# A change to a kernel

A Trainium2 kernel in raw Bass. Each change is traced through the code before it is run; then its result is given, and at the end why.

## The inputs

From the reference program:

~~~python
D_MODEL = 1024
BATCH = 1
SEQ = 512
DEPTH = 1
ATT_PATTERNS = ((128, 1), (512, 4), (2048, 16))
ATT_GROUPS = len(ATT_PATTERNS)
ATT_HEADS = 8
ATT_HEAD_DIM = 64
ATT_WIDTH = ATT_HEADS * ATT_HEAD_DIM
ATT_BLOCK = 128
RWKV_WIDTH = D_MODEL
RWKV_HEAD_DIM = 64
RWKV_HEADS = RWKV_WIDTH // RWKV_HEAD_DIM
DECAY_LORA = 64
AAA_LORA = 64
GATE_LORA = 160
D_FF = 2816
CONV_WIDTH = 3
N_BRANCHES = 2
ATT_IN = ATT_GROUPS * 3 * ATT_WIDTH
RWKV_IN = 3 * RWKV_WIDTH + DECAY_LORA + AAA_LORA + GATE_LORA
GATE_IN = N_BRANCHES * D_MODEL
N_IN = ATT_IN + RWKV_IN + GATE_IN
RMS_EPS = 1e-6
GN_EPS = 64e-5
CHUNK = 64
Q_BLOCK = 128
MLA_HEADS = 8
MLA_NOPE = 64
MLA_ROPE = 32
MLA_QK = MLA_NOPE + MLA_ROPE
MLA_V = 64
Q_LORA = 256
KV_LORA = 128
ROPE_BASE = 10000.0
CA_HEADS = 8
CA_HEAD_DIM = 64
LEFT_CHUNKS = 8
BAND = (LEFT_CHUNKS + 1) * CHUNK
MAX_REL = 256
MLA_WIDTH = MLA_HEADS * MLA_V
CA_WIDTH = CA_HEADS * CA_HEAD_DIM
N_GROUPS = 4
EXPERTS_PER_GROUP = 8
TOP_K = 2
EXPERT_FF = 256
def setup_inputs(seed=0):
    out = dict(first_inputs(seed))
    for name, value in second_inputs(seed + 1).items():
        if name != "x":
            out[name + "_2"] = value
    return out
def setup_inputs(seed=0):
    import zlib
    import numpy as np
    out = dict(_drawn_inputs(seed))
    spreads = {}
    factors = {'norm1_w': 2.967,
     'b_gate': 4.536,
     'w2': 7.34,
     'a0': 4.233,
     'k_k': 4.53,
     'k_a': 3.9,
     'lnx_w': 4.505,
     'lnx_b': 7.19,
     'conv_b': 3.769,
     'g_mix_2': 4.79,
     'g_q_2': 8.0,
     'g_kv_2': 8.0,
     'b_rg_2': 18.691,
     'b_re_2': 17.972,
     'g_final_2': 7.793,
     'g_ffn_2': 5.404}
    for name, (base, spread) in spreads.items():
        noise = np.random.default_rng([zlib.crc32(name.encode()), seed]).standard_normal(out[name].shape)
        drawn = base * np.exp(spread * noise) if base else spread * noise
        out[name] = __import__('jax').numpy.asarray(drawn.astype(out[name].dtype))
    for name, factor in factors.items():
        out[name] = (out[name] * factor).astype(out[name].dtype)
    return out
~~~

## The kernel

This version passes the check below. Parts that the changes do not touch are left out, as marked.

~~~python
from contextlib import ExitStack
import numpy as np
import concourse.bass as bass
from concourse import mybir
F32 = mybir.dt.float32
F32R = mybir.dt.float32r
I32 = mybir.dt.int32
ACT = mybir.ActivationFunctionType
ALU = mybir.AluOpType
AX = mybir.AxisListType
P = 128
T = 512
D = 1024
KT = D // P
R = 4
SLOT = 2048
# ... lines 17 to 22 left out
NEG = -1e30
SLOTS = 64
FF = 2816
# ... lines 26 to 32 stand in the diff
    COL_AT[_name] = NCOL
    NCOL += _n
def shape_constants():
    p = np.arange(P)[:, None]
    parts = []
    at = {}
    def add(name, a):
        at[name] = (sum(x.shape[1] for x in parts), a.shape[1])
        parts.append(np.ascontiguousarray(a, dtype=np.float32))
# ... lines 42 to 61 left out
    add("every4", np.where((back >= 0) & (back % 4 == 0), 0.0, NEG))
    add("every16", np.where((back >= 0) & (back % 16 == 0), 0.0, NEG))
    add("chunked", np.where(p // 64 >= w // 64 - 6, 0.0, NEG))
    add("before", p < np.arange(P)[None, :])
    add("slots", np.broadcast_to(np.arange(SLOTS)[None, :], (P, SLOTS)))
    add("rows", np.broadcast_to(SLOTS * np.arange(32)[None, :], (P, 32)))
# ... lines 68 to 81 stand in the diff
    PRODUCTS += [(f"y{_b}", "A")] + ([(f"x{_b}", "D")] if _b != LEVELS[-1] else []) + [(f"xT{_b}", "D")]
PRODUCTS += [("w1", "A"), ("sav", "A"), ("z", "A"), ("r", "D"), ("y0", "A"), ("g", "D"), ("h", "A")]
PNAMES = [n for n, _ in PRODUCTS]
# ... lines 85 to 90 left out
    if engine in PRODUCTS[i][1]:
# ... lines 92 to 95 left out
class Link:
    def __init__(self, eng, sem):
        self.eng, self.sem, self.n, self.off = eng, sem, 0, 0
# ... lines 99 to 102 left out
    def done(self, ins):
        self.eng.wait_ge(self.sem, self(ins))
def build(nc, a, stop=99):
    with ExitStack() as ctx:
# ... lines 107 to 110 left out
        def sem(name):
            return ctx.enter_context(nc.semaphore(name))
        ring = sb("ring", [P, R, SLOT])
        const = sb("const", [P, CONST_AT["near"][0]])
        cols = sb("cols", [P, NCOL])
        mod = sb("mod", [P, 48])[:, :]
        small = sb("small", [P, 160])
        hT = sb("hT", [P, KT, T])[:, :, :]
        arena = sb("arena", [P, 37888])
        ps = ctx.enter_context(nc.psum_tensor("ps", [P, 8, 512], F32))
        def area(at, *dims):
            n = int(np.prod(dims))
            v = arena[:, at:at + n]
            if len(dims) == 1:
                return v
            if len(dims) == 2:
                return v.rearrange("p (a b) -> p a b", b=dims[1])
            return v.rearrange("p (a b c) -> p a b c", b=dims[1], c=dims[2])
        def cst(name):
            o, n = CONST_AT[name]
            return const[:, o:o + n]
# ... lines 132 to 138 stand in the diff
        ST = area(12288, NCH, 8, C)
        BON = area(16384, 8, T)
# ... lines 141 to 152 left out
        xT = area(0, KT, T)
# ... lines 154 to 179 left out
        merged2, gate2 = area(6656, KT, T), area(4096, 2, T)
# ... lines 181 to 183 left out
        SG, MH = area(11264, 2, 2 * SLOTS), area(11520, 2, 2, SLOTS)
        YO = area(12288, 2, D)
# ... lines 186 to 192 stand in the diff
        SEL, F1, F2 = [area(15136 + 128 * i_, 4, 32) for i_ in range(3)]
        RK, RM = area(15520, 4, 32), area(15648, 4, 34)
# ... lines 195 to 198 left out
        EPSC, GNC, ZERO, ONE, ZSINK = [small[:, i:i + 1] for i in range(5)]
        NM, DEN, RD = small[:, 6:8], small[:, 8:10], small[:, 10:12]
        PK = small[:, 12:20].rearrange("p (a b) -> p a b", b=4)
        OMU, OKA, GAIN = small[:, 20:47], small[:, 48:56], small[:, 56:64]
        PLS = [small[:, 64:72], small[:, 72:80]]
        ZERO8 = small[:, 80:88]
        RSTD = sb("rstd", [P, T])[:, :]
        full = [sem(f"full{i}") for i in range(R)]
        half_done = sem("half_done")
        freed = {"A": sem("freed_by_act"), "D": sem("freed_by_dve")}
        act_link, dve_link, pool_link = sem("act_link"), sem("dve_link"), sem("pool_link")
# ... lines 210 to 216 stand in the diff
        emptA, emptD = sem("emptied_by_act"), sem("emptied_by_dve")
        chan, cum, decay, maskp = sem("chan_ready"), sem("cum_ready"), sem("decay_ready"), sem("masked_by_pool")
        stepped, state_ready = sem("stepped"), sem("state_ready")
        y_made, mean_made, var_made, g_made = sem("y_made"), sem("mean_made"), sem("var_made"), sem("g_made")
        y_added, centred, y_sq, y_root, y_final = [sem(n) for n in (
            "y_added", "centred", "y_squared", "y_rooted", "y_final")]
        gate_ready = sem("gate_ready")
        scored, masked, peaked, probbed, turned, turnedS, weighed, outed, oturned, oready, recipd = [sem(n) for n in (
            "scored", "masked", "peaked", "probbed", "turned", "turned_copied", "weighed", "outed",
# ... lines 226 to 232 stand in the diff
        routed, route_exp, h2_made, h2_ready, selected, ranked, counted, rounds_ready, indexed = [sem(n) for n in (
            "logits_made", "route_exp", "h2_made", "h2_ready", "selected", "ranked", "counted", "rounds_ready", "indexed")]
        gu_done, down_made, placed, gathered, xe_ready, silu_m, mhid = [sem(n) for n in (
            "gate_up_done", "down_made", "placed", "gathered", "tokens_ready", "moe_silu", "moe_hidden")]
        copied = {"A": sem("result_by_act"), "D": sem("result_by_dve")}
        y_stored = [sem("results_stored_even"), sem("results_stored_odd")]
        fetched = [sem(f"fetched{i}") for i in range(4)]
# ... lines 240 to 248 stand in the diff
            BEFORE[ph] = {"A": na, "D": nd}
            x_, y_ = HALVES.get(ph, (0, 0))
            na, nd = na + x_, nd + y_
        def full_value(m):
            up0, up1 = FIRST["up"], FIRST["up"] + 22
            ups = sum(1 for x in range(up0, min(m, up1 - 1) + 1) if x % R == m % R)
            return 16 * (m // R + 1 + ups)
        def drain_psum(pe, phase):
            for e in "AD":
                if BEFORE[phase][e]:
                    pe.wait_ge(freed[e], BEFORE[phase][e])
# ... lines 260 to 301 left out
        def _(sp):
            for src, dst in ((a["consts"][:, 0:CONST_AT["near"][0]], const[:]), (a["cols"], cols[:])):
                sp.dma_start(dst, src).then_inc(got_const, 16)
            xv = a["x"].rearrange("(k p) t -> p k t", p=P)
            n = [0]
            def load(src, parts=P):
                m = n[0]
                n[0] += 1
                if m >= R:
                    sp.wait_ge(half_done, 2 * (m - R) + 2)
                size = src.shape[1] * src.shape[2]
                dst = ring[0:parts, m % R, 0:size].rearrange("p (k c) -> p k c", c=src.shape[2])
# ... lines 314 to 335 stand in the diff
            load(wcols(a["w_in"], RW + 3072))
            load(wcols(a["w_in"], RW + 3328, 32))
            for q in range(4):
                for part in STREAMED:
                    load(wcols(a["w_in"], RW + part * D + q * 256))
            if stop < 2:
                return
            for g in range(4):
                load(wcols(a["w_in"], 7968 + D + g * 256))
                if g == 0:
                    sp.wait_ge(made, 8 * len(PRODUCTS))
                    sp.wait_ge(emptD, 4 * PER_QUAD["D"])
                    sp.wait_ge(emptA, 4 * PER_QUAD["A"])
                    sp.dma_start(G2[:, 0, :], a["g2"][0:128, :]).then_inc(got_g2, 16)
                    sp.dma_start(G2[0:32, 1, :], a["g2"][128:160, :]).then_inc(got_g2, 16)
# ... lines 351 to 366 stand in the diff
            if stop < 4:
                return
            for g in range(4):
                load(wcols(a["w_o"], g * 256))
                if g == 0:
                    sp.wait_ge(scored, len(units))
                    sp.dma_start(xT, xv).then_inc(got_x1, 16)
            upv = a["w_up"].rearrange("(k p) (g c) -> p g k c", p=P, g=2)
            first = n[0]
            def up_load(m, j):
                for g in range(2):
                    dst = ring[:, m % R, :].rearrange("p (g k c) -> p g k c", g=2, c=P)[:, g]
                    sp.dma_start(dst, upv[:, g, :, j]).then_inc(full[m % R], 8 * 2)
            with sp.Fori(0, 5) as i:
                for j in range(R):
                    m = first + j
                    sp.wait_ge(half_done, i * (2 * R) + (2 * (m - R) + 2))
                    up_load(m, bass.ds(i * (R * P) + j * P, P))
            for j in range(20, 22):
                m = first + j
                sp.wait_ge(half_done, 2 * (m - R) + 2)
                up_load(m, bass.ds(j * P, P))
            n[0] += 22
            dv = a["w_down"].rearrange("(k p) c -> p k c", p=P)
            for mm in range(4):
                for k0, k1 in ((0, 8), (8, 16), (16, 22)):
# ... lines 393 to 399 stand in the diff
            for c in range(6):
                load(wcols(a["w_in_2"], 416 + c * 256))
            for h in range(8):
                load(wcols(a["w_uq"], h * 256))
            for c in range(4):
                load(wcols(a["w_uk_2"], c * P, P))
# ... lines 406 to 418 left out
            first = n[0]
# ... lines 420 to 422 left out
            with sp.Fori(0, rounds) as r:
                with sp.Fori(0, 8) as i:
                    for j in range(4):
                        step = r * 32 + i * 4 + j
# ... lines 427 to 435 left out
        def _(pe):
            n = [0]
            def slot():
                m = n[0]
                n[0] += 1
                pe.wait_ge(full[m % R], full_value(m))
                return m
            def half(m, hf, bank, rhs, width=P, kts=KT, out=None, start=True, stop=True, inc=1, cols_=256, slot_=None):
                w = ring[:, m % R, 0:kts * cols_].rearrange("p (k c) -> p k c", c=cols_)
                dst = ps[0:width, bank, :] if out is None else out
# ... lines 446 to 448 left out
                mm.then_inc(half_done, inc)
            def wait_bank(phase, hh, who):
# ... lines 451 to 454 left out
            def norm_sum(k_norm):
                pe.wait_ge(squared, k_norm + 1)
# ... lines 457 to 495 stand in the diff
                return
            pe.wait_ge(normed, 1)
            drain_psum(pe, "lora")
# ... lines 499 to 532 left out
            for q in range(4):
                if q == 0:
                    drain_psum(pe, "rkv")
                for s in range(2):
                    j = 2 * q + s
                    def lora(A, B, j=j):
# ... lines 539 to 701 left out
            def attend(u0, us, parts_of, s_banks):
# ... lines 703 to 710 left out
                def turn(i):
                    n_ = parts_of(us[i], i)["tiles"]
                    pe.wait_ge(probbed, u0 + i + 1)
                    for t_ in range(n_):
                        if t_ % 4 == 0:
                            g = turn_n[0]
                            turn_n[0] += 1
                            if g >= 2:
                                pe.wait_ge(turnedS, g - 1)
                        mm = pe.transpose(ps[:, 4 + g % 2, t_ % 4 * P:t_ % 4 * P + P],
                                          prob[(u0 + i) % 2][:, t_ * P:t_ * P + P], ident)
                        if t_ % 4 == 3 or t_ == n_ - 1:
                            mm.then_inc(turned, 1)
# ... lines 724 to 770 left out
            first = n[0]
# ... lines 772 to 793 left out
            for mm_ in range(4):
                for part, kts in enumerate((8, 8, 6)):
# ... lines 796 to 800 left out
                    for hf in range(2):
                        hh = 2 * mm_ + hf
                        if hh >= 4 and part == 0:
                            pe.wait_ge(freed["D"], BEFORE["down"]["D"] + hh - 3)
# ... lines 805 to 809 left out
                                               start=(kt == 0 and i_ == 0), stop=(kt == FT - 1 and i_ == 2))
                        mm.then_inc(half_done, 1)
# ... lines 812 to 820 stand in the diff
            for t in range(7):
                m = slot()
# ... lines 823 to 906 left out
            first = n[0]
# ... lines 908 to 916 left out
            with pe.Fori(0, rounds) as r:
                with pe.Fori(0, 8) as i:
                    for j in range(4):
                        par = j % 2
                        step = r * 32 + i * 4 + j
# ... lines 922 to 946 left out
            for k in range(KT):
                if k >= 2:
                    pe.wait_ge(freed["D"], BEFORE["moe"]["D"] + k - 1)
# ... lines 950 to 954 left out
        def _(act):
            lk = Link(act, act_link)
            act.wait_ge(got_const, 32)
            def norm_squares(k_norm, src):
                act.activation(hT, src, ACT.Square).then_inc(squared, 1)
# ... lines 960 to 985 stand in the diff
            for i, (dst, rows) in enumerate(((LOW, P), (GLO, P), (GLO2, 32))):
                act.wait_ge(half_done, 2 * FIRST["lora"] + (1, 2, 4)[i])
                act.activation(dst[0:rows], ps[0:rows, i, :], ACT.Identity,
                               scale=OMU[0:rows, 24 + i:25 + i], bias=ZERO[0:rows]).then_inc(scaled, 1)
            act.wait_ge(freed["D"], BEFORE["lora"]["D"] + 1)
            act.activation(LOW[0:64], LOW[0:64], ACT.Tanh).then_inc(act_link, 1)
            act.wait_ge(freed["D"], BEFORE["lora"]["D"] + 3)
# ... lines 993 to 995 left out
            act.activation(ZSINK, ZERO, ACT.Copy).then_inc(lora_ready, 1)
# ... lines 997 to 999 left out
            def empty_copied(q, name, s, dst):
                made_wait(q, name, s)
                act.activation(dst, ps[:, product_bank(name, s), :], ACT.Copy).then_inc(emptA, 1)
            for q in range(4):
# ... lines 1004 to 1012 left out
                def scale_own(i):
# ... lines 1014 to 1016 left out
                    act.activation(tmp[hf][part], ps[:, (q * 6 + i) % 4, :], ACT.Identity,
                                   scale=OMU[:, o:o + 1], bias=ZERO).then_inc(scaled, 1)
# ... lines 1019 to 1067 left out
            def gates(phase, at):
                for g in range(4):
                    for hf in range(2):
                        i = 2 * g + hf
                        act.wait_ge(half_done, 2 * FIRST[phase] + 4 * g + hf + 1)
                        if i >= 2:
                            act.wait_ge(freed["D"], BEFORE[phase]["D"] + i - 1)
                        elif i == 0:
                            act.wait_ge(freed["D"], BEFORE[phase]["D"])
                        gb, bias = (gate, col("b_gate", at + i)) if at is not None else (gate2, ZERO)
                        act.activation(gb[:, i % 2, :], ps[:, i % 2, :], ACT.Sigmoid, bias=bias).then_inc(freed["A"], 1)
            act.wait_ge(y_final, 8)
            gates("rw_out", 8)
# ... lines 1081 to 1086 stand in the diff
            for i in range(6):
                act.wait_ge(half_done, 2 * FIRST["v"] + 2 * i + 1)
                act.activation(VT[:, 0:2, i * 256:i * 256 + 256], ps[:, 2 * i % 4, :].rearrange("p (a b) -> p a b", b=256),
                               ACT.Copy).then_inc(freed["A"], 1)
            turn_n = [0]
            def attend(u0, us, parts_of, prob, probT, OT):
                def exps(i):
# ... lines 1094 to 1096 left out
                    act.activation(prob[u % 2][:, 0:n_], prob[u % 2][:, 0:n_], ACT.Exp, scale=parts_of(us[i], i)["scale"],
                                   bias=NM[:, u % 2:u % 2 + 1], accum_out=DEN[:, u % 2:u % 2 + 1]).then_inc(probbed, 1)
# ... lines 1099 to 1150 left out
            def up_scale(jj, hb, cb):
                for g in range(2):
# ... lines 1153 to 1155 left out
                    act.activation(cvt[jj % 2][g], ps[:, (2 * jj + g) % 4, :], ACT.Identity,
                                   scale=up_col(2, g, jj, cb), bias=up_col(3, g, jj, cb)).then_inc(convd, 1)
# ... lines 1158 to 1175 left out
            for jj in range(18, 22):
                up_scale(jj, ident_[0], ident_[1])
                weights_high(jj + 2) if jj < 20 else down_weights_high(jj - 20)
# ... lines 1179 to 1194 stand in the diff
                act.wait_ge(half_done, 2 * FIRST[phase] + v)
                act.activation(dst, src, ACT.Copy).then_inc(freed["A"], 1)
# ... lines 1197 to 1205 left out
            act.wait_ge(freed["D"], BEFORE["in2"]["D"] + 1)
# ... lines 1207 to 1209 left out
            act.activation(LRT[:, 0, :], ps[:, 6, :], ACT.Sqrt, scale=1.0 / 256, bias=EPSC).then_inc(lat_root, 1)
# ... lines 1211 to 1244 left out
            with act.Fori(0, rounds) as r:
                with act.Fori(0, 8) as i:
                    for j in range(4):
                        par = j % 2
                        step = r * 32 + i * 4 + j
# ... lines 1250 to 1264 left out
        def _(pool):
# ... lines 1266 to 1268 left out
            for q in range(4):
                for li, b in enumerate(LEVELS):
                    for s in range(2):
                        dst = tmp[s][6 if li % 2 == 0 else 8]
# ... lines 1273 to 1277 left out
                        pool.tensor_tensor(chunks(dst), chunks(tmp[s][5]), rep(cst(f"level{b}"), NCH), ALU.mult).then_inc(maskp, 1)
            def weights_low(j, value):
                pool.wait_ge(w_high, value)
                slot_ = (FIRST["up"] + j) % R
                pool.tensor_tensor(W_LOW[:, slot_, :], ring[:, slot_, :], W_HIGH[:, j % 2, :].bitcast(F32), ALU.subtract).then_inc(w_low, 1)
# ... lines 1283 to 1287 left out
            for d in range(12):
                slot_, size = (FIRST["down"] + d) % R, (2048, 2048, 1536)[d % 3]
                pool.wait_ge(w_high, 22 + d + 1)
                pool.tensor_tensor(W_LOW[:, slot_, 0:size], ring[:, slot_, 0:size], W_HIGH[:, d % 2, 0:size].bitcast(F32),
# ... lines 1292 to 1299 stand in the diff
            pool.wait_ge(bias_row, 16)
            pool.tensor_copy(BROW[0:8, 0:255], BROW[0:8, 255:256].broadcast_to([8, 255])).then_inc(pool_link, 1)
# ... lines 1302 to 1304 left out
            pool.dma_start(BT, bass.AP(a["bias_scratch"].tensor, 127, [[639, P], [P * 640, 8], [1, T]])).then_inc(got_bias, 16)
            if stop < 6:
                return
            pool.wait_ge(half_done, 2 * FIRST["w_out2"])
            pool.wait_ge(freed["D"], BEFORE["w_out2"]["D"])
            pool.dma_start(WR[:, :, 0:4], a["w_rg_2"].rearrange("(k p) c -> p k c", p=P)).then_inc(got_router, 16)
            pool.dma_start(WR[:, :, 4:36], a["w_re_2"].rearrange("(k p) c -> p k c", p=P)).then_inc(got_router, 16)
            pool.dma_start(MCON, a["consts"][:, CONST_AT["before"][0]:NCONST]).then_inc(got_router, 16)
            pool.dma_start(BRT, a["b_router"].partition_broadcast(P)).then_inc(got_router, 16)
            pool.wait_ge(rounds_ready, 1)
            rounds = pool.value_load(NRD[0:1, 0:1].bitcast(I32), min_val=1, max_val=T // SLOTS)
            with pool.Fori(0, rounds) as r:
# ... lines 1317 to 1319 left out
                pool.tensor_tensor(SINK[:, 10:11], ZERO, ZERO, ALU.add).then_inc(round_held, 1)
                for tt in range(4):
                    for w in range(2):
                        pool.indirect_dma_start(GY[:, 2 * tt + w, :], None, a["y_scratch"],
                                                bass.IndirectOffsetOnAxis(ap=IDX[:, 2 * tt + w:2 * tt + w + 1], axis=0)).then_inc(fetched[tt], 16)
                pool.wait_ge(round_held, r + 1)
        @block.vector
        def _(dve):
            lk = Link(dve, dve_link)
            tt, ts, stt = dve.tensor_tensor, dve.tensor_scalar, dve.scalar_tensor_tensor
            lk(dve.memset(EPSC, EPS))
            lk(dve.memset(GNC, GN_EPS))
            dve.memset(ZERO, 0.0).then_inc(dve_link, 1)
            lk.n += 1
# ... lines 1334 to 1345 stand in the diff
                lk.done(dve.reciprocal(RSTD, RSTD))
                lk.done(tt(dst, src, rep(RSTD, KT), ALU.mult))
            def norm_apply(k_norm, src, g, shift, dst, scaled_=False):
                if not scaled_:
                    norm_scale(k_norm, src, dst)
                for k in range(KT):
                    if shift is None:
                        ins = ts(dst[:, k, :], dst[:, k, :], g[:, k:k + 1], None, ALU.mult)
                    else:
# ... lines 1355 to 1365 stand in the diff
            sc_n = 0
            def shift(dst, bank, mu, rows=P):
# ... lines 1368 to 1370 left out
                stt(dst[0:rows, 1:T], ps[0:rows, bank, 0:T - 1], mu[0:rows], dst[0:rows, 1:T],
# ... lines 1372 to 1377 left out
            def empty_masked(q, name, s, dst, mask):
                made_wait(q, name, s)
                tt(chunks(dst), chunks(ps[:, product_bank(name, s), :]), rep(mask, NCH), ALU.mult).then_inc(emptD, 1)
# ... lines 1381 to 1488 left out
            def gated(phase, first, gate, merged):
                for i in range(8):
                    g, hf = divmod(i, 2)
                    dve.wait_ge(half_done, 2 * FIRST[phase] + 4 * g + 2 + hf + 1)
                    dve.wait_ge(freed["A"], BEFORE[phase]["A"] + i + 1)
# ... lines 1494 to 1498 left out
            gated("rw_out", True, gate, merged)
            if stop < 3:
                return
            dve.wait_ge(freed["A"], BEFORE["qk"]["A"])
# ... lines 1503 to 1512 stand in the diff
                    pt = parts_of(us[i], i)
                    dve.wait_ge(scored, u + 1)
# ... lines 1515 to 1517 left out
                    for g, (_, _, bk, n_) in enumerate(pt["scores"]):
                        ins = dve.tensor_tensor_reduce(out=prob[u % 2][:, o:o + n_], in0=ps[:, bk, 0:n_], in1=pt["masks"][g],
                                                       scale=1.0, scalar=NEG, op0=ALU.add, op1=ALU.max,
                                                       accum_out=PK[:, u % 2, g:g + 1])
# ... lines 1522 to 1535 left out
                def outs(i):
# ... lines 1537 to 1542 left out
                    ts(otok[w % 2][:, pt["out"]], ps[:, 6 + u % 2, 0:64], RD[:, u % 2:u % 2 + 1], None, ALU.mult).then_inc(outed, 1)
# ... lines 1544 to 1552 left out
            attend(0, units, parts1, PROB1[0], PROB1[2])
            gated("at_out", False, gate, merged)
# ... lines 1555 to 1570 stand in the diff
            for k in range(KT):
                dve.wait_ge(h_high, k + 1)
                ins = tt(H_LOW[:, k, :], hT[:, k, :], H_HIGH[:, k, :].bitcast(F32), ALU.subtract)
            ins.then_inc(normed, 1)
            D0, H0 = BEFORE["up"]["D"], 2 * FIRST["up"]
            def up_slot(jj, cb, lbase):
                for g in range(2):
                    dst, bank = cvt[jj % 2][g], (2 * jj + g) % 4
                    dve.wait_ge(convd, 2 * cb(jj) + (g + 1) if isinstance(cb(jj), int) else cb(jj) * 2 + (g + 1))
                    stt(dst[:, 1:T], ps[:, bank, 0:T - 1], up_col(1, g, jj, cb), dst[:, 1:T], ALU.mult, ALU.add).then_inc(dve_link, 1)
                    dve.wait_ge(dve_link, lbase(g + 1))
                    stt(dst[:, 2:T], ps[:, bank, 0:T - 2], up_col(0, g, jj, cb), dst[:, 2:T], ALU.mult, ALU.add).then_inc(freed["D"], 1)
# ... lines 1583 to 1595 left out
            def up_col(tap, g, jj, cb):
                base = COL_AT["conv_w"] + tap * 44 + g * FT
                i = cb(jj)
                return cols[:, base + i:base + i + 1] if isinstance(i, int) else cols[:, bass.ds(i + base, 1)]
            l0 = lk.n
            for jj in range(2):
                up_slot(jj, lambda v: v, lambda v: l0 + 4 * jj + v)
            with dve.Fori(0, 5) as i:
# ... lines 1604 to 1618 stand in the diff
            C2 = float(np.float32(int((2 * np.pi - C1) * 2 ** 22) / 2 ** 22))
            C3 = float(2 * np.pi - C1 - C2)
            PI_ = float(np.nextafter(np.float32(np.pi), np.float32(0)))
            lk.done(dve.tensor_copy(ANG[:, 2, :], ANG[:, 3, :].bitcast(I32)))
            lk.done(ts(ANG[:, 2, :], ANG[:, 2, :], cst("freq"), None, ALU.mult))
# ... lines 1624 to 1646 left out
                dve.tensor_copy(dst, src).then_inc(freed["D"], 1)
# ... lines 1648 to 1665 left out
            for h in range(8):
                dve.wait_ge(half_done, 2 * FIRST["lat2"] + 2 * h + 2)
                tt(ROT[r, h % 2, :], ps[r, (2 * h + 1) % 4, :], SIN[r], ALU.mult).then_inc(freed["D"], 1)
                dve.wait_ge(freed["A"], BEFORE["lat2"]["A"] + h + 1)
                dve.wait_ge(freed["D"], BEFORE["lat2"]["D"] + h + 1)
                lk.done(tt(QA[r, h, :], QA[r, h, :], COS[r], ALU.mult))
                lk.done(tt(QA[r, h, :], QA[r, h, :], ROT[r, h % 2, :], ALU.add))
            for o in range(17, 24, 2):
                psum_out("lat2", KA[0:64, o - 16, :], ps[0:64, o % 4, :], o + 1)
            for o in (25, 27):
                c, hf = divmod(o - 24, 2)
                psum_out("lat2", VA[:, 2 * hf:2 * hf + 2, c * 256:c * 256 + 256], tok2(ps[:, o % 4, :]), o + 1)
            ts(ONE, ZERO, 1.0, None, ALU.add).then_inc(band_ready, 1)
            attend(32, units, parts_mla, PROB2[0], PROB2[2])
# ... lines 1680 to 1688 stand in the diff
            t4 = lambda v, k: v[:, 0:4 * k].rearrange("p (t k) -> p t k", k=k)
            lk.done(tt(RL, ps[:, 7, 0:144].rearrange("p (t c) -> p t c", c=36), rep(BRT, 4), ALU.add))
# ... lines 1691 to 1764 left out
            with dve.Fori(0, rounds) as r:
# ... lines 1766 to 1772 left out
                with dve.Fori(0, 8) as i:
                    for j in range(4):
                        par = j % 2
                        step = r * 32 + i * 4 + j
# ... lines 1777 to 1780 left out
                        dve.wait_ge(gu_done, step * 2 + 4)
                        dve.wait_ge(silu_m, step + 1)
                        tt(MH[:, par].rearrange("p f s -> p (f s)"), ps[:, 2 + par, 2 * SLOTS:4 * SLOTS], SG[:, par, :],
                           ALU.mult).then_inc(mhid, 1)
                        dve.wait_ge(down_made, step + 3)
                        dve.wait_ge(y_stored[par], r * 256 + i * 32 + (j // 2 * 16 + 16))
                        dve.tensor_copy(YO[0:SLOTS, par, 512:D], ps[0:SLOTS, 5 + 2 * par, :]).then_inc(copied["D"], 1)
                dve.wait_ge(placed, r * 32 + 34)
                ts(RM, RM, -float(SLOTS), None, ALU.add).then_inc(round_link, 1)
                dve.wait_ge(round_link, r * 5 + 5)
                for tt_ in range(4):
                    dve.wait_ge(fetched[tt_], r * 32 + 32)
                    stt(GX[:, tt_, :], GY[:, 2 * tt_, :], WGT_IN[:, 2 * tt_:2 * tt_ + 1], GX[:, tt_, :],
                        ALU.mult, ALU.add).then_inc(half_mixed, 1)
                    if tt_ >= 1:
                        mix_second(r, tt_ - 1)
# ... lines 1797 to 1803 stand in the diff
            dve.wait_ge(tail_link, 1)
            tt(hT, xT, rep(RSTD, KT), ALU.mult).then_inc(tail_link, 1)
            dve.wait_ge(tail_link, 2)
            for k in range(KT):
                ts(hT[:, k, :], hT[:, k, :], col("g_final_2", k), None, ALU.mult).then_inc(out_scaled, 1)
def kernel(**inputs):
# ... lines 1810 to 1813 left out
    arrays = layout({k: _np.asarray(v) for k, v in inputs.items()})
# ... lines 1815 to 1824 left out
def layout(x):
# ... lines 1826 to 1834 left out
    arrays = {"cols": np.ascontiguousarray(np.concatenate(parts, axis=1)), "consts": CONSTS,
# ... lines 1836 to 1840 left out
    arrays["w_uq"] = np.zeros((256, 8, 2, P), uq.dtype)
    arrays["w_uq"][:, :, 0, :96] = uq
    arrays["w_uq"][:, :, 1, :96] = uq[:, :, swap]
    arrays["w_uq"] = arrays["w_uq"].reshape(256, 2048)
    kvr = np.zeros((D, 3, P), uq.dtype)
    kvr[:, 0] = x["w_in_2"][0][:, 256:384]
# ... lines 1847 to 1853 stand in the diff
    arrays["b_router"] = np.ascontiguousarray(np.concatenate([x["b_rg_2"], x["b_re_2"]], axis=1))
    return arrays
~~~

## The check

Each version is built for the chip and then run in the instruction-level simulator with its race detector on. The run must end, and the outputs must be finite and agree with the reference within bounds. A version can fail by a data race, a semaphore race, a deadlock, NaN or inf, wrong values, a read of memory that it has not written, or a refusal by the build. The simulator fills memory that was never written with NaN and refuses most reads of bytes that still belong to an earlier tile.

## Change 1, to the kernel above

~~~diff
--- before.py
+++ after.py
@@ -26,7 +26,7 @@
 FT = FF // P
 COLS = [("b_ada", 48), ("norm1_w", 8), ("b_gate", 16), ("mu", 27), ("w0", 8), ("a0", 8), ("k_k", 8), ("k_a", 8),
         ("r_k", 8), ("lnx_w", 8), ("lnx_b", 8), ("norm2_w", 8), ("conv_w", 132), ("conv_b", 44), ("norm_f_w", 8),
-        ("c", 8), ("c_2", 8), ("b_ada_2", 48), ("g_mix_2", 8), ("g_q_2", 2), ("g_kv_2", 1), ("g_ffn_2", 8),
+        ("b_ada_2", 48), ("g_mix_2", 8), ("g_q_2", 2), ("g_kv_2", 1), ("g_ffn_2", 8),
         ("g_final_2", 8)]
 COL_AT, NCOL = {}, 0
 for _name, _n in COLS:
@@ -68,14 +68,16 @@
     return np.concatenate(parts, axis=1), at
 CONSTS, CONST_AT = shape_constants()
 NCONST = CONSTS.shape[1]
-PHASES = [("ada1", 24), ("lora", 2), ("rkv", 12), ("rw_out", 8), ("qk", 12), ("v", 6), ("at_out", 8), ("w_o", 4),
-          ("up", 22), ("down", 12), ("ada2", 24), ("in2", 9), ("lat2", 14), ("mla_out", 8), ("band_out", 8),
+PHASES = [("ada1", 8), ("lora", 2), ("rkv", 12), ("rw_out", 8), ("qk", 12), ("v", 6), ("at_out", 8), ("w_o", 4),
+          ("up", 22), ("down", 12), ("in2", 9), ("lat2", 14), ("mla_out", 8), ("band_out", 8),
           ("w_out2", 4), ("moe", 96)]
 FIRST, _n = {}, 0
 for _name, _k in PHASES:
     FIRST[_name] = _n
     _n += _k
 STREAMED = (1, 0, 2)
+ADA_TILES = 80
+ADA_STEPS = [range(ADA_TILES * i // 18, ADA_TILES * (i + 1) // 18) for i in range(18)]
 PRODUCTS = [("lora", "A"), ("ssq", "A"), ("bonus", "D"), ("tv", "A"), ("tat", "A"), ("tbh", "A"), ("tkh", "A"),
             ("ab", "D"), ("abT", "D"), ("akT", "D"), ("rbT", "D"), ("rkT", "D")]
 for _b in LEVELS:
@@ -132,7 +134,9 @@
         def col(name, i=0, n=1):
             return cols[:, COL_AT[name] + i:COL_AT[name] + i + n]
         ident, ones, headones, eye64 = cst("ident"), cst("ones"), cst("headones"), cst("eye64")
-        MROW = area(12288, 4, 256)
+        C_FIRST = area(0, D)
+        C_ROW, C2_ROW = area(29440, D), area(34816, D)
+        ADA_TILE = [area(at, D) for at in (35840, 36864)]
         x_in = area(20480, KT, T)
         RT, Y0 = area(0, 8, T), area(4096, 8, T)
         GT = area(8192, 8, NCH, C)
@@ -186,7 +190,7 @@
         WR, BRT = area(12288, KT, 36), area(12576, 36)
         RL = area(12672, 4, 36)
         rt_ = [area(12832 + 160 * i, 160) for i in range(12)]
-        C2S = small[:, 88:96]
+        mod2 = small[:, 96:144]
         rt_e = area(14880, 20)
         MCON = area(14912, 224)
         BEF, SLOT_NO, ROWS = MCON[:, 0:128], MCON[:, 128:192], MCON[:, 192:224]
@@ -210,7 +214,8 @@
         got_const, got_x, got_lora, got_g2, got_masks, got_x1 = [sem(n) for n in (
             "got_const", "got_x", "got_lora", "got_g2", "got_masks", "got_x1")]
         squared, summed, rooted, normed = sem("squared"), sem("summed"), sem("rooted"), sem("normed")
-        mod_ready, row_copied, mod_turned = sem("mod_ready"), sem("row_copied"), sem("mod_turned")
+        consts_made, got_c, got_c2, c2_ready = sem("consts_made"), sem("got_c"), sem("got_c2"), sem("c2_ready")
+        ada_full, ada_used = [sem("ada_even_loaded"), sem("ada_odd_loaded")], sem("ada_used")
         scaled = sem("scaled")
         lora_ready = sem("lora_ready")
         made = sem("made")
@@ -226,7 +231,7 @@
             "out_turned", "out_ready", "reciprocal_ready")]
         h_piece, h_high, w_high, w_low = [sem(n) for n in ("h_piece", "h_high_made", "weights_high_made", "weights_low_made")]
         convd, silud, hidd = sem("conv_scaled"), sem("silu_ready"), sem("hidden_ready")
-        silu_c, got_bias, got_pos, got_router = sem("silu_c"), sem("got_bias"), sem("got_positions"), sem("got_router")
+        got_bias, got_pos, got_router = sem("got_bias"), sem("got_positions"), sem("got_router")
         bias_row, bias_out = sem("bias_row"), sem("bias_out")
         lat_sq, lat_sum, lat_root, lat_ready = [sem("latent_" + n) for n in ("squared", "summed", "rooted", "ready")]
         angled, rotated, band_ready = sem("angled"), sem("sines"), sem("band_ready")
@@ -240,9 +245,9 @@
         mixed, mix_turned, round_link, half_mixed, round_held = [sem(n) for n in ("mixed", "mix_turned", "round_link", "half_mixed", "round_held")]
         tail_link, out_scaled = sem("tail_link"), sem("out_scaled")
         stored = sem("stored")
-        HALVES = {"ada1": (0, 1), "lora": (0, 3), "rkv": (0, 24), "rw_out": (8, 8), "qk": (12, 12), "v": (6, 6),
+        HALVES = {"lora": (0, 3), "rkv": (0, 24), "rw_out": (8, 8), "qk": (12, 12), "v": (6, 6),
                   "at_out": (8, 8), "w_o": (0, 8), "up": (0, 44), "down": (0, 8),
-                  "ada2": (0, 1), "in2": (9, 8), "lat2": (14, 14), "mla_out": (8, 8), "band_out": (8, 8),
+                  "in2": (9, 8), "lat2": (14, 14), "mla_out": (8, 8), "band_out": (8, 8),
                   "w_out2": (0, 8), "moe": (0, 8)}
         BEFORE, na, nd = {}, 0, 0
         for ph, _k in PHASES:
@@ -314,22 +319,20 @@
                 sp.dma_start(dst, src).then_inc(full[m % R], 16)
             def wcols(w, c0, nc_=256):
                 return w.rearrange("(k p) c -> p k c", p=P)[:, :, c0:c0 + nc_]
-            def stream(w, count, at=0, step=256):
-                first = n[0]
-                wv = w.rearrange("(k p) c -> p k c", p=P)
-                with sp.Fori(0, count // R) as i:
-                    for j in range(R):
-                        m = first + j
-                        sp.wait_ge(half_done, i * (2 * R) + (2 * (m - R) + 2))
-                        sp.dma_start(ring[:, m % R, :].rearrange("p (k c) -> p k c", c=256),
-                                     wv[:, :, bass.ds(i * (R * 256) + (at + j * 256), 256)]).then_inc(full[m % R], 16)
-                n[0] += count // R * R
-            for j in range(R):
-                load(wcols(a["w_ada"], j * 256))
-            sp.dma_start(x_in, xv).then_inc(got_x, 16)
+            adav = [a[name].rearrange("(j p) k -> p j k", p=P) for name in ("w_ada", "w_ada_2")]
+            sp.dma_start(C_FIRST, a["c"].partition_broadcast(P)).then_inc(got_c, 16)
+            for j in range(8):
+                load(adav[0][:, 2 * j:2 * j + 2, :])
+                if j == 1:
+                    sp.dma_start(x_in, xv).then_inc(got_x, 16)
             sp.dma_start(W2A2[0:64, :], a["w2"]).then_inc(got_lora, 16)
             sp.dma_start(W2A2[64:128, :], a["a2"]).then_inc(got_lora, 16)
-            stream(a["w_ada"], 20, at=4 * 256)
+            def load_ada(step):
+                for i in ADA_STEPS[step]:
+                    if i >= 2:
+                        sp.wait_ge(ada_used, i - 1)
+                    w, j = (0, 16 + i) if i < 32 else (1, i - 32)
+                    sp.dma_start(ADA_TILE[i % 2], adav[w][:, j, :]).then_inc(ada_full[i % 2], 16)
             RW = 4608
             if stop < 1:
                 return
@@ -351,16 +354,27 @@
                 load(wcols(a["w_rwkv_out"], g * 256))
             if stop < 3:
                 return
+            step = 0
             for g in range(3):
                 for part in range(2):
                     for c in range(2):
                         load(wcols(a["w_in"], g * 1536 + part * 512 + c * 256))
+                        if step >= 3:
+                            load_ada(step - 3)
+                        step += 1
+                        if step == 3:
+                            sp.wait_ge(half_done, 2 * FIRST["qk"])
+                            sp.dma_start(C_ROW, a["c"].partition_broadcast(P)).then_inc(got_c, 16)
+                            sp.dma_start(C2_ROW, a["c_2"].partition_broadcast(P)).then_inc(got_c2, 16)
                 if g == 0:
-                    sp.wait_ge(half_done, 2 * FIRST["qk"])
                     sp.dma_start(masks, a["consts"][:, CONST_AT["near"][0]:CONST_AT["near"][0] + 1792]).then_inc(got_masks, 16)
             for g in range(3):
                 for c in range(2):
                     load(wcols(a["w_in"], g * 1536 + 1024 + c * 256))
+                    load_ada(step - 3)
+                    step += 1
+            for i in range(step - 3, step):
+                load_ada(i)
             for g in range(4):
                 load(wcols(a["w_in"], 7968 + g * 256))
                 load(wcols(a["w_att_out"], g * 256))
@@ -393,7 +407,6 @@
                     load(dv[:, k0:k1, mm * 256:mm * 256 + 256])
             if stop < 5:
                 return
-            stream(a["w_ada_2"], 24)
             load(wcols(a["w_in_2"], 0))
             load(wcols(a["w_kvr"], 0))
             load(wcols(a["w_kvr"], 256, 128))
@@ -457,39 +470,7 @@
                 for k in range(KT):
                     mm = pe.matmul(ps[:, 6, :], ones, hT[:, k, :], start=(k == 0), stop=(k == KT - 1))
                 mm.then_inc(summed, 1)
-            def ada(block_no, cvec):
-                def turn(at, j):
-                    for hf in range(2):
-                        o = ps[:, 7, at + hf:at + hf + 1] if isinstance(at, int) else ps[:, 7, bass.ds(at + hf, 1)]
-                        mm = pe.matmul(o, MROW[0:1, j % 4, hf * P:hf * P + P], ones[0:1, 0:1], start=True, stop=True)
-                    return mm
-                def one_slot(i, s_):
-                    m = first + s_
-                    pe.wait_ge(full[m % R], i * 16 + full_value(m))
-                    pe.wait_ge(row_copied, i * 4 + (24 * block_no + s_ + 1))
-                    w = ring[:, m % R, :].rearrange("p (k c) -> p k c", c=256)
-                    for k in range(KT):
-                        mm = pe.matmul(ps[0:1, s_ % 4, 0:256], cvec(k), w[:, k, :], start=(k == 0), stop=(k == KT - 1))
-                    mm.then_inc(half_done, 2)
-                    if s_ >= 2:
-                        turn(i * 8 + 2 * (s_ - 2), s_ - 2)
-                first = n[0]
-                one_slot(0, 0)
-                one_slot(0, 1)
-                with pe.Fori(0, 3) as i:
-                    for j in range(2, 6):
-                        one_slot(i, j)
-                norm_sum(3 * block_no)
-                with pe.Fori(0, 2) as i:
-                    for j in range(14, 18):
-                        one_slot(i, j)
-                one_slot(0, 22)
-                one_slot(0, 23)
-                pe.wait_ge(row_copied, 24 * block_no + 26)
-                turn(44, 22)
-                turn(46, 23).then_inc(mod_turned, 1)
-                n[0] += 24
-            ada(0, lambda k: col("c", k))
+            norm_sum(0)
             def h_(k):
                 return hT[:, k, :]
             if stop < 1:
@@ -812,9 +793,7 @@
             norm_sum(2)
             if stop < 5:
                 return
-            pe.wait_ge(silu_c, 1)
-            drain_psum(pe, "ada2")
-            ada(1, lambda k: C2S[:, k:k + 1])
+            norm_sum(3)
             pe.wait_ge(normed, 4)
             drain_psum(pe, "in2")
             o = 0
@@ -960,26 +939,10 @@
             def norm_root(k_norm):
                 act.wait_ge(summed, k_norm + 1)
                 act.activation(RSTD, ps[:, 6, :], ACT.Sqrt, scale=1.0 / D, bias=EPSC).then_inc(rooted, 1)
-            def copy_rows(phase, i, slots_):
-                for s_ in slots_:
-                    act.wait_ge(half_done, i * 8 + (2 * FIRST[phase] + 2 * s_ + 2))
-                    act.activation(MROW[0:1, s_ % 4, :], ps[0:1, s_ % 4, 0:256], ACT.Copy).then_inc(row_copied, 1)
-            def modulation_rows(phase, squares, root):
-                copy_rows(phase, 0, range(2))
-                with act.Fori(0, 2) as i:
-                    copy_rows(phase, i, range(2, 6))
-                squares()
-                copy_rows(phase, 0, range(10, 14))
-                root()
-                with act.Fori(0, 2) as i:
-                    copy_rows(phase, i, range(14, 18))
-                copy_rows(phase, 0, range(22, 24))
-            act.wait_ge(mod_ready, 1)
-            act.activation(small[:, 5:6], ZERO, ACT.Copy).then_inc(row_copied, 2)
-            def squares0():
-                act.wait_ge(got_x, 16)
-                norm_squares(0, x_in)
-            modulation_rows("ada1", squares0, lambda: norm_root(0))
+            act.wait_ge(consts_made, 1)
+            act.wait_ge(got_x, 16)
+            norm_squares(0, x_in)
+            norm_root(0)
             if stop < 1:
                 return
             act.wait_ge(got_lora, 32)
@@ -1081,6 +1044,8 @@
             if stop < 3:
                 return
             act.wait_ge(freed["D"], BEFORE["qk"]["D"])
+            act.wait_ge(got_c2, 16)
+            act.activation(C2_ROW, C2_ROW, ACT.Silu).then_inc(c2_ready, 1)
             for i in range(12):
                 act.wait_ge(half_done, 2 * FIRST["qk"] + 2 * i + 1)
                 act.activation(QK[:, 2 * i, :], ps[:, 2 * i % 4, :], ACT.Copy).then_inc(freed["A"], 1)
@@ -1179,16 +1144,14 @@
                 up_silu(jj, *ident_)
             for d in range(2, 12):
                 down_weights_high(d)
-            act.wait_ge(freed["D"], BEFORE["ada2"]["D"])
+            act.wait_ge(freed["D"], BEFORE["in2"]["D"])
             norm_squares(2, xT)
             norm_root(2)
             if stop < 5:
                 return
-            act.activation(C2S, col("c_2", 0, 8), ACT.Silu).then_inc(silu_c, 1)
-            def squares3():
-                act.wait_ge(normed, 3)
-                norm_squares(3, xT)
-            modulation_rows("ada2", squares3, lambda: norm_root(3))
+            act.wait_ge(normed, 3)
+            norm_squares(3, xT)
+            norm_root(3)
             act.wait_ge(angled, 1)
             act.activation(ANG[:, 0:2, :], ANG[:, 0:2, :], ACT.Sin, bias=ZERO).then_inc(rotated, 1)
             def psum_out(phase, o, dst, src, v):
@@ -1292,8 +1255,8 @@
                                    ALU.subtract).then_inc(w_low, 1)
             if stop < 5:
                 return
-            pool.wait_ge(half_done, 2 * FIRST["ada2"])
-            pool.wait_ge(freed["D"], BEFORE["ada2"]["D"])
+            pool.wait_ge(half_done, 2 * FIRST["in2"])
+            pool.wait_ge(freed["D"], BEFORE["in2"]["D"])
             pool.dma_start(BROW[0:8, 255:640], a["rel_reversed"][:, 0:385]).then_inc(bias_row, 16)
             pool.dma_start(CH, a["consts"][:, CONST_AT["chunked"][0]:CONST_AT["chunked"][0] + T]).then_inc(got_pos, 16)
             pool.dma_start(ANG[:, 3, :].bitcast(I32), a["positions"].partition_broadcast(P)).then_inc(got_pos, 16)
@@ -1334,12 +1297,24 @@
             dve.wait_ge(dve_link, lk.n)
             dve.wait_ge(got_const, 32)
             lk.done(ts(OMU, col("mu", 0, 27), -1.0, 1.0, ALU.mult, ALU.add))
-            ts(OKA, col("k_a", 0, 8), -1.0, 1.0, ALU.mult, ALU.add).then_inc(mod_ready, 1)
-            def modulation(phase, bias):
-                dve.wait_ge(mod_turned, 1 if phase == "ada1" else 2)
-                lk.done(tt(mod[:], ps[:, 7, 0:48], bias, ALU.add))
-            def gain(which, w):
-                lk.done(ts(GAIN, mod[:, which * 24 + 8:which * 24 + 16], 1.0, None, ALU.add))
+            ts(OKA, col("k_a", 0, 8), -1.0, 1.0, ALU.mult, ALU.add).then_inc(consts_made, 1)
+            def dot(dst, w, c):
+                return dve.tensor_tensor_reduce(out=w, in0=w, in1=c, scale=1.0, scalar=0.0, op0=ALU.mult, op1=ALU.add, accum_out=dst)
+            def ada_first(j):
+                dve.wait_ge(full[j % R], full_value(j))
+                for i in range(2):
+                    dot(mod[:, 2 * j + i:2 * j + i + 1], ring[:, j % R, i * D:i * D + D], C_FIRST).then_inc(half_done, 1)
+            def ada_rest(step):
+                if step == 0:
+                    dve.wait_ge(got_c, 32)
+                for i in ADA_STEPS[step]:
+                    if i == 32:
+                        dve.wait_ge(c2_ready, 1)
+                    dve.wait_ge(ada_full[i % 2], 16 * (i // 2 + 1))
+                    dst, c = (mod[:, 16 + i:17 + i], C_ROW) if i < 32 else (mod2[:, i - 32:i - 31], C2_ROW)
+                    dot(dst, ADA_TILE[i % 2], c).then_inc(ada_used, 1)
+            def gain(m, which, w):
+                lk.done(ts(GAIN, m[:, which * 24 + 8:which * 24 + 16], 1.0, None, ALU.add))
                 lk.done(tt(GAIN, GAIN, w, ALU.mult))
             def norm_scale(k_norm, src, dst):
                 dve.wait_ge(rooted, k_norm + 1)
@@ -1355,11 +1330,16 @@
                         ins = ts(dst[:, k, :], dst[:, k, :], g[:, k:k + 1], shift[:, k:k + 1], ALU.mult, ALU.add)
                     if k == KT - 1:
                         ins.then_inc(normed, 1)
+            dve.wait_ge(got_c, 16)
+            for j in range(4):
+                ada_first(j)
             dve.wait_ge(got_x, 16)
             norm_scale(0, x_in, hT)
-            modulation("ada1", col("b_ada", 0, 48))
-            gain(0, col("norm1_w", 0, 8))
-            ts(ONE, ZERO, 1.0, None, ALU.add).then_inc(freed["D"], 1)
+            for j in range(4, 8):
+                ada_first(j)
+            dve.wait_ge(half_done, 16)
+            lk.done(tt(mod[:, 0:16], mod[:, 0:16], col("b_ada", 0, 16), ALU.add))
+            gain(mod, 0, col("norm1_w", 0, 8))
             norm_apply(0, x_in, GAIN, mod[:, 0:8], hT, scaled_=True)
             if stop < 1:
                 return
@@ -1503,10 +1483,15 @@
             for i in range(12):
                 dve.wait_ge(half_done, 2 * FIRST["qk"] + 2 * i + 2)
                 dve.tensor_copy(QK[:, 2 * i + 1, :], ps[:, (2 * i + 1) % 4, :]).then_inc(freed["D"], 1)
+                ada_rest(i)
             for i in range(6):
                 dve.wait_ge(half_done, 2 * FIRST["v"] + 2 * i + 2)
                 dve.tensor_copy(VT[:, 2:4, i * 256:i * 256 + 256],
                                 ps[:, (2 * i + 1) % 4, :].rearrange("p (a b) -> p a b", b=256)).then_inc(freed["D"], 1)
+                ada_rest(12 + i)
+            dve.wait_ge(ada_used, ADA_TILES)
+            lk.done(tt(mod[:, 16:48], mod[:, 16:48], col("b_ada", 16, 32), ALU.add))
+            lk.done(tt(mod2, mod2, col("b_ada_2", 0, 48), ALU.add))
             def attend(u0, us, parts_of, prob, otok):
                 def peaks(i):
                     u = u0 + i
@@ -1555,16 +1540,16 @@
             if stop < 4:
                 return
             dve.wait_ge(got_x1, 16)
-            def residual(phase, gcol):
+            def residual(phase, gates):
                 for i in range(8):
                     if phase == "down":
                         dve.wait_ge(half_done, 2 * FIRST[phase] + 6 * (i // 2) + 4 + i % 2 + 1)
                     else:
                         dve.wait_ge(half_done, 2 * FIRST[phase] + i + 1)
-                    stt(xT[:, i, :], ps[:, i % 4, :], mod[:, gcol + i:gcol + i + 1], xT[:, i, :],
+                    stt(xT[:, i, :], ps[:, i % 4, :], gates[:, i:i + 1], xT[:, i, :],
                         ALU.mult, ALU.add).then_inc(freed["D"], 1)
-            residual("w_o", 16)
-            gain(1, col("norm2_w", 0, 8))
+            residual("w_o", mod[:, 16:24])
+            gain(mod, 1, col("norm2_w", 0, 8))
             norm_scale(1, xT, hT)
             for k in range(KT):
                 ts(hT[:, k, :], hT[:, k, :], GAIN[:, k:k + 1], mod[:, 24 + k:25 + k], ALU.mult, ALU.add).then_inc(h_piece, 1)
@@ -1604,15 +1589,13 @@
                 for jj in range(2, 2 + R):
                     up_slot(jj, lambda v: i * 4 + v, lambda v: i * 16 + (l0 + 4 * jj + v))
             lk.n = l0 + 88
-            residual("down", 40)
+            residual("down", mod[:, 40:48])
             norm_apply(2, xT, col("norm_f_w", 0, 8), None, xT)
             if stop < 5:
                 return
             norm_scale(3, xT, hT)
-            modulation("ada2", col("b_ada_2", 0, 48))
-            gain(0, col("g_mix_2", 0, 8))
-            ts(ONE, ZERO, 1.0, None, ALU.add).then_inc(freed["D"], 1)
-            norm_apply(3, xT, GAIN, mod[:, 0:8], hT, scaled_=True)
+            gain(mod2, 0, col("g_mix_2", 0, 8))
+            norm_apply(3, xT, GAIN, mod2[:, 0:8], hT, scaled_=True)
             dve.wait_ge(got_pos, 32)
             ROUND = 12582912.0
             C1 = 6.28125
@@ -1680,9 +1663,9 @@
             attend(64, units, parts_band, PROB2[0], PROB2[2])
             gated("mla_out", True, gate2, merged2)
             gated("band_out", False, gate2, merged2)
-            residual("w_out2", 16)
-            gain(1, col("g_ffn_2", 0, 8))
-            norm_apply(4, xT, GAIN, mod[:, 24:32], hT)
+            residual("w_out2", mod2[:, 16:24])
+            gain(mod2, 1, col("g_ffn_2", 0, 8))
+            norm_apply(4, xT, GAIN, mod2[:, 24:32], hT)
             if stop < 6:
                 return
             dve.wait_ge(routed, 1)
@@ -1797,7 +1780,7 @@
                 mix_second(r, 3)
             for k in range(KT):
                 dve.wait_ge(mix_turned, k + 1)
-                stt(xT[:, k, :], ps[:, 2 + k % 2, :], mod[:, 40 + k:41 + k], xT[:, k, :], ALU.mult, ALU.add).then_inc(freed["D"], 1)
+                stt(xT[:, k, :], ps[:, 2 + k % 2, :], mod2[:, 40 + k:41 + k], xT[:, k, :], ALU.mult, ALU.add).then_inc(freed["D"], 1)
             dve.wait_ge(rooted, 6)
             dve.wait_ge(rooted, 6)
             dve.reciprocal(RSTD, RSTD).then_inc(tail_link, 1)
@@ -1847,7 +1830,10 @@
     kvr[:, 1, 64:96] = x["w_in_2"][0][:, 384:416]
     kvr[:, 2, 64:96] = x["w_in_2"][0][:, np.r_[400:416, 384:400]]
     arrays["w_kvr"] = kvr.reshape(D, 384)
-    for name in ("w_ada", "w_in", "w2", "a2", "g2", "w_att_out", "w_rwkv_out", "w_o", "w_up", "w_down", "w_ada_2",
+    arrays["c"], arrays["c_2"] = np.ascontiguousarray(x["c"]), np.ascontiguousarray(x["c_2"])
+    for name in ("w_ada", "w_ada_2"):
+        arrays[name] = np.ascontiguousarray(x[name][0].T)
+    for name in ("w_in", "w2", "a2", "g2", "w_att_out", "w_rwkv_out", "w_o", "w_up", "w_down",
                  "w_in_2", "w_uk_2", "w_uv_2", "w_oa_2", "w_ob_2", "w_out_2", "w_rg_2", "w_re_2", "w_gate_2",
                  "w_up_2", "w_down_2"):
         arrays[name] = np.ascontiguousarray(x[name][0])
~~~

### Trace

1. The diff in order.
 - COLS drops `c`, `c_2`. PHASES: ada1 goes from 24 slots to 8, ada2 is gone. ADA_STEPS is added.
 - MROW is replaced by C_FIRST (arena 0), C_ROW (29440), C2_ROW (34816), two ADA_TILEs (35840, 36864). C2S is replaced by `mod2 = small[:, 96:144]`.
 - Semaphores: mod_ready, row_copied, mod_turned, silu_c out; consts_made, got_c, got_c2, c2_ready, ada_full x2, ada_used in. HALVES loses ada1, ada2.
 - SP: `stream` removed; 8 slots of transposed w_ada go through the ring, 80 tiles through ADA_TILE during qk and v.
 - PE: `ada` removed, only `norm_sum(0)` and `norm_sum(3)` remain.
 - ACT: row copies removed, Silu on C2_ROW added. Pool: waits renamed to in2.
 - DVE: dot products, gains from mod or mod2. Layout: w_ada and w_ada_2 transposed, c and c_2 as arrays.

2. Slot numbers. FIRST is now lora 8, rkv 10, rw_out 22, qk 30, v 42, at_out 48, w_o 56, up 60, down 82, in2 94. The old values were up 76, down 98, in2 134. Each shift is 16 or 40, both multiples of R=4, so every ring slot number m % R is preserved.

3. Shapes. w_ada is [6144, 1024] after `.T`, so `(j p) k -> p j k` gives j=48. `adav[0][:, 2 * j:2 * j + 2, :]` is 2 x 1024 = 2048 elements, one full SLOT. Eight loads fill mod[:, 0:16]; 32 tiles fill mod[:, 16:48]; 48 fill mod2. The sum 32 + 48 matches ADA_TILES = 80. The last tile ends at 37888, the arena's end. The broadcast of c, presumably [1, 1024], has the form already used for b_router.

4. Is the ring refilled too early in ada1? SP for m=4 waits half_done 2; `ada_first(0)` gives two increments through `.then_inc(half_done, 1)`. The dots overwrite their own slot in place, before those increments. m=7 waits 8, met by the first four `ada_first` calls. x_in is queued after load 1, so the ACT square, PE sum and root between the halves of the loop can proceed. `dve.wait_ge(half_done, 16)` closes the read of mod[:, 0:16]. No cycle here.

5. PE startup. `norm_sum(0)` waits squared 1; ACT increments it after got_const, consts_made and got_x, so `ones` and hT are written. Then `pe.wait_ge(normed, 1)` and `drain_psum(pe, "lora")`, with BEFORE["lora"]["D"] now 0, so that wait vanishes; the normed chain already covers bank 6.

6. Which slot does PE take next? PE's counter starts with `n = [0]`, and `slot()` does `m = n[0]`, `n[0] += 1`, `pe.wait_ge(full[m % R], full_value(m))`. The old `ada` ended with `n[0] += 24`, matching FIRST["lora"] = 24. That line goes with the block, and the replacement is only `norm_sum(0)`. Nothing in the PE hunk adds the 8 ring slots that DVE now consumes. The `n = [0]` line is context outside every hunk, so it remains 0. SP's own counter did advance through its eight `load` calls, so its lora load is m=8.

7. Consequence in numbers. SP's first lora load has m=8 and ring slot 0, waits half_done >= 10, and on completion brings full[0] to 48 (m=0: 16, m=4: 32, m=8: 48). PE's first `slot()` after ada1 returns m=0: ring slot 0, wait full[0] >= full_value(0) = 16*(0+1+0) = 16. That was met by the very first w_ada load. The PE matmul reads ring slot 0 while the m=8 DMA writes it.

8. Does another wait order them? PE's chain is normed 1, from DVE after half_done 16, after the full waits of m=0..7. Those full waits reach full[0] >= 32 at most. SP's m=8 DMA was released by half_done 10, but its completion is observed only through full[0] = 48, which neither DVE nor PE has awaited. The got_lora DMAs were issued before load 8, and the Trainium skill's DMA page states that completion is not FIFO per issuing engine; their semaphore does not cover load 8. So the read is unordered with the DMA write. The unseen part of the lora code can only call `slot` as defined, unless it sets n itself; the old flow, which reached it with n at 24, needed no such setting.

9. Does it heal later? rkv in PE gets m=2.. where SP has 10..; each wait is 32 below the needed value. At up the PE's `first = n[0]` is 52 while SP has 60, so the counter stays short. The offset of 8 keeps the physical slot right, which hides the mistake from the addresses but not from the waits. No wait grows too large, so this causes no hang.

10. The ada2 removal: the second `ada` also advanced n by 24, while SP's `stream` of w_ada_2 is removed too, so that part is consistent on both sides. Only the ada1 slots are lost.

11. Tile streaming: could SP and DVE lock? SP's `load_ada(0)` comes after four qk loads; i=2 waits ada_used 1, which DVE gives after copy 0 (half_done 62) with got_c 32. Middle: `load_ada(8)` after load 11 needs dots from `ada_rest(7)` and `ada_rest(8)`, whose qk slots 7 and 8 are loaded. Last: `load_ada(17)` follows all 18 loads. Tile i is reloaded after `sp.wait_ge(ada_used, i - 1)`, so dot i-2 is done. The chain advances.

12. C_ROW, C2_ROW and the tiles are first written after half_done 60, when rw_out's matmuls are done. What else sits at 29440 and 34816 is in lines left out. Silu in place is closed by `dve.wait_ge(c2_ready, 1)` at i == 32. The masks DMA lost its own wait, but SP passed the same wait before it at step 3.

13. Norm 3: ACT waits normed 3 before squares into hT, and PE's bank 6 write waits squared 4, after ACT's root 2. `mod2` columns 96 to 143 lie inside the 160 of small, and `ada_used` 80 precedes the bias adds.

14. Ranking. The certain fault is the PE slot counter left at 0: the first lora matmul reads ring slot 0 with no wait on the load that fills it. The race detector should report an SP DMA write against a PE read. Wrong values may follow on a chip, but the race comes first. The forecast is a data race.

Verdict before the run: it fails with a data race (chance of passing: 4 in 100).

### Result

The version failed with a data race.

~~~text
RaceCondition: Single-core race (core 0)
READ(ring) without proper synchronization with prior op WRITE(ring) that updates full0 to 48, but this READ only waited on full0 >= 32. The prior op is SDMA packets on HWDGE queue of SP (qSPDynamicHW) engines 0,1,2,3,4,5,6,7,8,9,10,11,12,13,14,15 (#14 on engine 0).
Prior Instruction I-78 :  SP DMACopy wait:S[half_done]>=10 out=[dt.float32@ring_set:[[8192, 128], [256, 8], [1, 256]]] in=[dt.float32@in_w_in_set+7680:[[10016, 128], [1282048, 8], [1, 256]]] queue=qSPDynamicHW mode=Copy oob_is_err=True cce_op=AluOpType.bypass single_packet=False ant_dge_precooked=True  update:S[full0]+=16
Current Instruction I-653 :  PE Matmult wait:S[full0]>=16 out=[dt.float32@ps_set:[[4096, 128], [1, 512]]] in=[dt.float32@hT_set:[[4096, 128], [1, 512]], dt.float32@ring_set:[[8192, 128], [1, 128]]] start_tensor_calc=True stop_tensor_calc=False tile_size=(128, 128) tile_position=(0, 0) 
~~~

## Trying a fix

Steps 6 to 8 found this: I-78 is the m=8 lora load that raises `full0` to 48, while Matmult I-653 asks only for 16 and has waited for at most 32. PE's counter must skip the eight `ada1` slots; `ada2` needs no skip.

~~~diff
--- before.py
+++ after.py
@@ -472,4 +472,5 @@
                 mm.then_inc(summed, 1)
             norm_sum(0)
+            n[0] += 8
             def h_(k):
                 return hT[:, k, :]
~~~

PE's first lora slot becomes m=8, whose wait is 48 on `full[0]`, the value that the load brings. Later slots and both `first` values then match SP's and `FIRST`, with no slots owed for `ada2`. No wait exceeds what SP supplies. The risk lies in what the first race hid: `C_ROW`, `C2_ROW` and the two tiles may overlap areas in left-out lines, and the streamed dot products have not yet run. The printed waits look complete. Chance of passing: 79 in 100.

The patched version passed the check.

The pass confirms that the skipped eight slots close the race, and that the new buffers and streamed dot products raise no further fault in this check; the patched version was not run on a chip. The patch cures the fault: PE takes the slots that SP loads, with no added order and nothing of the change given up. The printed code shows no other place to mend, since both sides dropped the `ada2` slots.

## Why change 1 failed

The deciding rule, from the Trainium skill's DMA page, is that landed data is known only from the full completion count. Before the change, `n[0] += 24` at the end of `ada` kept PE's waits equal to the counts of the loads that it read. A chip could be harmed too: PE could multiply the products that the in-place dots of `ada_first` left in the slot (not run).

The trace in hindsight. The forecast was right, and by the right cause. Step 6 decided it: "Nothing in the PE hunk adds the 8 ring slots that DVE now consumes." Steps 7 and 8 hold as well, and gave before the run the numbers that the message prints.

The result settles the doubt in step 8 about the left-out lora code: it did not reset the counter. Step 12 left the arena overlap at 29440 and 34816 to unprinted lines; the patched version passed the same check with those buffers in place. The trace named no second fault, and the run of the patched version showed none.

To carry over. When work on ring slots moves from one engine to another, check that every engine that later takes slots by its own counter still skips the moved ones. A counter left behind by a multiple of the ring size keeps the addresses right and leaves only the semaphore waits too small.
